# A change to a kernel

A Trainium2 kernel in Tile. Each change is traced through the code before it is run; then its result is given, and at the end why.

## The inputs

From the reference program:

~~~python
D_MODEL = 2048
BATCH = 1
SEQ = 512
DEPTH = 1
CHUNK = 64
HEAD_DIM = 128
N_HEADS_SB = 8
N_HEADS_FOX = 8
W_SB = N_HEADS_SB * HEAD_DIM
W_FOX = N_HEADS_FOX * HEAD_DIM
MIX_WIDTH = W_SB + W_FOX
IN_COLS = 3 * W_SB + 3 * W_FOX + N_HEADS_FOX
D_FF = 4 * D_MODEL
Q_BLOCK = 128
EPS = 1e-6
kernel_name = "hybrid_stickbreaking_fox_block"
_drawn_inputs = setup_inputs
def setup_inputs(seed: int = 0) -> dict:
    key = jax.random.key(seed)
    ks = jax.random.split(key, 12)
    f32 = jnp.float32
    x = jax.random.normal(ks[0], (BATCH, SEQ, D_MODEL), f32)
    g_attn = 1.0 + 0.05 * jax.random.normal(ks[1], (DEPTH, D_MODEL), f32)
    w_in = jax.random.normal(ks[2], (DEPTH, D_MODEL, IN_COLS), f32) * D_MODEL ** -0.5
    b_f = jax.random.uniform(ks[3], (DEPTH, N_HEADS_FOX), f32, 1.0, 4.0)
    g_out_sb = 1.0 + 0.05 * jax.random.normal(ks[4], (DEPTH, W_SB), f32)
    g_out_fox = 1.0 + 0.05 * jax.random.normal(ks[5], (DEPTH, W_FOX), f32)
    w_out = jax.random.normal(ks[6], (DEPTH, MIX_WIDTH, D_MODEL), f32) * MIX_WIDTH ** -0.5
    g_mlp = 1.0 + 0.05 * jax.random.normal(ks[7], (DEPTH, D_MODEL), f32)
    w_up = jax.random.normal(ks[8], (DEPTH, D_MODEL, D_FF), f32) * D_MODEL ** -0.5
    w_down = jax.random.normal(ks[9], (DEPTH, D_FF, D_MODEL), f32) * D_FF ** -0.5
    g_final = 1.0 + 0.05 * jax.random.normal(ks[10], (D_MODEL,), f32)
    return {"x": x, "g_attn": g_attn, "w_in": w_in, "b_f": b_f,
            "g_out_sb": g_out_sb, "g_out_fox": g_out_fox, "w_out": w_out,
            "g_mlp": g_mlp, "w_up": w_up, "w_down": w_down, "g_final": g_final}
def setup_inputs(seed=0):
    import zlib
    import numpy as np
    out = dict(_drawn_inputs(seed))
    spreads = {}
    factors = {}
    for name, (base, spread) in spreads.items():
        noise = np.random.default_rng([zlib.crc32(name.encode()), seed]).standard_normal(out[name].shape)
        drawn = base * np.exp(spread * noise) if base else spread * noise
        out[name] = __import__('jax').numpy.asarray(drawn.astype(out[name].dtype))
    for name, factor in factors.items():
        out[name] = (out[name] * factor).astype(out[name].dtype)
    return out
~~~

## The kernel

This version passes the check below.

~~~python
from contextlib import ExitStack
import concourse.bass as bass
import concourse.tile as tile
from concourse import mybir
from concourse._compat import with_exitstack
from concourse.masks import make_identity
F32 = mybir.dt.float32
F32R = mybir.dt.float32r
AF = mybir.ActivationFunctionType
ALU = mybir.AluOpType
PSUM = bass.MemoryType.PSUM
P = 128
NT = 512
TB = NT // P
D = 2048
KC = D // P
NH = 8
DFF = 4 * D
EPS = 1e-6
SCALE = P ** -0.5
NEG = -1.0e30
WSB = NH * P
O1 = 6 * WSB
NU = DFF // P // 2
OFF_Q = [896, 1024, 512, 0]
OFF_T = [0, 512, 1024, 896]
@with_exitstack
def block_kernel(ctx, tc, x, g_attn, w_in, b_f, g_out_sb, g_out_fox, w_out, g_mlp, w_up, w_down, g_final, y):
    nc = tc.nc
    pe, act, dve, pool, sp = nc.tensor, nc.scalar, nc.vector, nc.gpsimd, nc.sync
    x = x[0]
    y = y[0]
    w_in, w_out, w_up, w_down = w_in[0], w_out[0], w_up[0], w_down[0]
    cp = ctx.enter_context(tc.tile_pool(name="const", bufs=1))
    wp = ctx.enter_context(tc.tile_pool(name="w", bufs=3))
    cp.tile([P, 96], F32, name="pad0")
    pad = ctx.enter_context(tc.tile_pool(name="pad", bufs=1, side="right"))
    pad.tile([P, 120], F32, name="pad2")
    up_cm = tc.tile_pool(name="u", bufs=1, side="right")
    up = up_cm.__enter__()
    dp = ctx.enter_context(tc.tile_pool(name="dp", bufs=1, space=bass.MemoryType.DRAM))
    acc_cm = tc.tile_pool(name="acc", bufs=4, space=PSUM)
    acc = acc_cm.__enter__()
    lows = [None]
    def split(hi, lo, src, scale=None):
        if scale is None:
            ins = act.copy(hi, src)
            lows[0] = dve.tensor_tensor(lo, src, hi.bitcast(F32), op=ALU.subtract)
        else:
            ins = act.mul(hi, src, scale)
            dve.scalar_tensor_tensor(lo, src, scale, hi.bitcast(F32), op0=ALU.mult, op1=ALU.subtract)
        return ins
    more_parts, turn = [], [0]
    def hi_lo(n):
        turn[0] += 1
        i = turn[0] % (3 + len(more_parts))
        if i >= 3:
            return [w[:, :n] for w in more_parts[i - 3]()]
        return [wp.tile([P, 2 * NT], F32R, tag=f"w{c}", name=f"w{c}")[:, :n] for c in "hl"]
    def load_w(src, a, b):
        raw = wp.tile([P, a, b], F32, tag="wraw", name="wraw")
        src = src if isinstance(src, list) else [src]
        for i, r in enumerate(src):
            n = b // len(src)
            sp.dma_start(raw[:, :, i * n:(i + 1) * n], r)
        out = []
        per = min(a, 2 * NT // b)
        for i in range(0, a, per):
            hi, lo = (w.rearrange("p (a b) -> p a b", a=per) for w in hi_lo(per * b))
            split(hi, lo, raw[:, i:i + per, :])
            out += [(hi[:, j, :], lo[:, j, :]) for j in range(per)]
        return out
    def mm3(out, sh, sl, mh, ml, first, last):
        pe.matmul(out, sh, mh, start=first, stop=False, skip_group_check=True)
        pe.matmul(out, sh, ml, start=False, stop=False, skip_group_check=True)
        pe.matmul(out, sl, mh, start=False, stop=last, skip_group_check=True)
    def rsqrt(out, v, a, b):
        act.activation(a, v, AF.Ln)
        act.activation(a, a, AF.Exp, scale=-0.5)
        dve.scalar_tensor_tensor(b, a, -0.5, v, op0=ALU.mult, op1=ALU.mult)
        dve.tensor_tensor(b, b, a, op=ALU.mult)
        dve.scalar_tensor_tensor(out, b, 1.5, a, op0=ALU.add, op1=ALU.mult)
    def row_rstd(ss, name):
        v = cp.tile([P, TB], F32, name=name + "v")
        dve.tensor_reduce(v, ss, axis=mybir.AxisListType.X, op=ALU.add)
        dve.tensor_scalar(v, v, 1.0 / D, EPS, op0=ALU.mult, op1=ALU.add)
        a = cp.tile([P, TB], F32, name=name + "a")
        b = cp.tile([P, TB], F32, name=name + "b")
        rsqrt(v, v, a, b)
        return v
    def along_free(trp, r, wide):
        for t in range(TB):
            dve.tensor_copy(wide[:, t * P:(t + 1) * P], r[:, t:t + 1].to_broadcast([P, P]))
        ps = trp.tile([P, NT], F32, tag="tr", name="trb")
        for t in range(TB):
            pe.transpose(ps[:, t * P:(t + 1) * P], wide[:, t * P:(t + 1) * P], ident)
        return ps
    def u_tile(c):
        return tuple(up.tile([P, NT], F32R, tag=f"u{p}{c}", name=f"u{p}") for p in "hl")
    ident = cp.tile([P, P], F32, name="ident")
    make_identity(nc, ident)
    g_rows = cp.tile([KC, P], F32, name="g_rows")
    act.dma_start(g_rows, g_attn[0].rearrange("(h p) -> h p", p=P))
    act.preload_act_table_set("natural_log_exp_and_others")
    g_in = cp.tile([P, KC], F32, name="g_in")
    g_rest = cp.tile([P, KC + 2 * NH], F32, name="g_rest")
    g_up, g_sb, g_fx = g_rest[:, :KC], g_rest[:, KC:KC + NH], g_rest[:, KC + NH:]
    bf = cp.tile([P, NH], F32, name="bf")
    cp.tile([P, 16], F32, name="pad1")
    ss1 = cp.tile([P, TB, 4], F32, name="ss1")[:, :, :2]
    ss2 = cp.tile([P, TB, 4], F32, name="ss2")
    ss3 = cp.tile([P, TB, 4], F32, name="ss3")
    mixp_cm = tc.tile_pool(name="mix", bufs=1, side="right")
    mixp = mixp_cm.__enter__()
    mixed = mixp.tile([P, 2 * NH, NT], F32, name="mixed")
    with (
        tc.tile_pool(name="hp", bufs=1) as hp,
        tc.tile_pool(name="att", bufs=1, side="right") as at,
    ):
        utri = at.tile([P, P], F32R, name="utri")
        onesr = at.tile([P, P], F32R, name="onesr")
        hH = hp.tile([P, KC, NT], F32R, name="hH")
        hL = hp.tile([P, KC, NT], F32R, name="hL")
        xq = x.rearrange("(t p) c -> p t c", p=P)
        def transpose_x(k, trp):
            c, i = divmod(k, 4)
            ps = trp.tile([P, NT], F32, tag="tr", name="tr")
            for t in range(TB):
                pe.transpose(ps[:, t * P:(t + 1) * P], mixed[:, 4 * c + t, i * P:(i + 1) * P], ident)
            return split(hH[:, k, :], hL[:, k, :], ps, g_in[:, k:k + 1])
        def accumulate_v(c0, m, steps, prepare=None, more=None):
            per = NT // m
            banks = [acc.tile([P, NT], F32, tag="acc", name="accv") for _ in range(2 if more is not None else TB // per)]
            if more is not None:
                banks += [more.tile([P, NT], F32, tag="more", name="accm") for _ in range(2)]
            ps = [banks[t // per][:, t % per * m:(t % per + 1) * m] for t in range(TB)]
            k1 = 0
            for step in steps:
                k0, k1 = k1, k1 + step
                if prepare is not None:
                    prepare(k0, step)
                w = load_w([w_in[k0 * P:(k0 + step) * P, c:c + m // len(c0)].rearrange("(a p) c -> p a c", p=P) for c in c0],
                           step, m)
                for t in range(TB):
                    ts = slice(t * P, (t + 1) * P)
                    for i in range(step):
                        k = k0 + i
                        mm3(ps[t], hH[:, k, ts], hL[:, k, ts], *w[i], k == 0 and t % per == 0, k == KC - 1)
            return ps
        def take_v(ps, pairs=1):
            vs = [tuple(at.tile([P, TB, 2 * P], F32R, tag=f"v{c}", name=f"v{c}", bufs=3) for c in "hl") for _ in range(pairs)]
            for t in range(TB):
                for i, (vh, vl) in enumerate(vs):
                    split(vh[:, t, :], vl[:, t, :], ps[t][:, i * 2 * P:(i + 1) * 2 * P], r1[:, t:t + 1])
            return vs
        def project_q(c0, c, rb):
            ps = acc.tile([P, NT], F32, tag="acc", name="accq")
            step = 8
            for k0 in range(0, KC, step):
                w = load_w(w_in[k0 * P:(k0 + step) * P, c0:c0 + P].rearrange("(a p) c -> p a c", p=P), step, P)
                for i in range(step):
                    k = k0 + i
                    mm3(ps, *w[i], hH[:, k, :], hL[:, k, :], k == 0, k == KC - 1)
            f = at.tile([P, NT], F32, tag="uh4", name="qf")
            dve.tensor_tensor(f, ps, rb, op=ALU.mult)
            hi, lo = u_tile(c)
            split(hi, lo, f)
            return hi, lo
        def wide(name, dt=F32):
            return at.tile([P, 1280], dt, tag=name, name=name)
        def scores(q, k):
            s = atp.tile([P, 1536], F32, tag="s", name="s")
            for i in (3, 2, 0, 1):
                n = (i + 1) * P
                qs = slice(i * P, (i + 1) * P)
                mm3(s[:, OFF_Q[i]:OFF_Q[i] + n], q[0][:, qs], q[1][:, qs], k[0][:, :n], k[1][:, :n], i != 0, True)
            return s[:, :1280]
        def rows(w):
            return [w[:, OFF_Q[i]:OFF_Q[i] + (i + 1) * P] for i in range(TB)]
        def causal(w, op, fill):
            for d, n in ((w[:, P:1280].rearrange("p (a b) -> p a b", b=384)[:, :, 256:], 3), (w[:, 896:1024], 1)):
                pool.affine_select(out=d, in_=d, compare_op=op, fill=fill, base=0,
                                   pattern=[[0, n], [-1, P]] if n > 1 else [[-1, P]], channel_multiplier=1)
        def weigh(h, v, hc, w, gv, left=2):
            pt = atp.tile([P, 1536], F32, tag="s", name="pt")
            with ExitStack() as after:
                for i in range(TB)[::-1]:
                    for j in range(i + 1):
                        ins = pe.transpose(pt[:, OFF_T[j] + (i - j) * P:OFF_T[j] + (i - j + 1) * P],
                                           w[:, OFF_Q[i] + j * P:OFF_Q[i] + (j + 1) * P], ident)
                        if (i, j) == (TB - 1, 0):
                            after.enter_context(tc.issue_after(ins.ins))
            ph, pl = wide("ph", F32R), wide("pl", F32R)
            split(ph, pl, pt[:, :1280])
            hs = slice(hc * P, (hc + 1) * P)
            if left == 0:
                oq = atp.tile([P, 1536], F32, tag="s", name="oq")
                o, q = oq[:, :NT], oq[:, NT:2 * NT]
            else:
                o, q = atp.tile([P, NT], F32, tag="o", name="o"), None
            for j in range(TB):
                n = NT - j * P
                js = slice(OFF_T[j], OFF_T[j] + n)
                mm3(o[:, j * P:], v[0][:, j, hs], v[1][:, j, hs], ph[:, js], pl[:, js], j == 0, j == TB - 1)
            if left == 0:
                os_, ra = (at.tile([P, NT], F32, name=f"{c}_last") for c in ("os", "ra"))
            else:
                os_ = at.tile([P, NT], F32, tag="ul4", name="os")
                ra = at.tile([P, NT], F32, tag="uh5", name="ra")
            if left == 1:
                n1 = at.tile([P, 2 * NT], F32, tag="vh", name="n1", bufs=3)
                n2 = at.tile([P, 2 * NT], F32R, tag="vl", name="n2", bufs=3)
            else:
                n1, n2 = wide("ph"), wide("pl", F32R)
            sq, va = n1[:, :NT], n1[:, NT:2 * NT]
            sh, sl = n2[:, :NT], n2[:, NT:2 * NT]
            act.copy(os_, o)
            dve.tensor_tensor(sq, os_, os_, op=ALU.mult)
            split(sh, sl, sq)
            if q is None:
                q = atp.tile([P, NT], F32, tag="o", name="ssq")
            pe.matmul(q, onesr, sh, start=True, stop=False)
            pe.matmul(q, onesr, sl, start=False, stop=True)
            dve.tensor_scalar(va, q, 1.0 / P, EPS, op0=ALU.mult, op1=ALU.add)
            rsqrt(va, va, ra, sq)
            dve.scalar_tensor_tensor(mixed[:, h, :], os_, gv, va, op0=ALU.mult, op1=ALU.mult)
        def attend_sb(h, v, hc, q, k):
            s = scores(q, k)
            w = wide("w")
            act.activation(w, s, AF.Abs)
            act.activation(w, w, AF.Exp, scale=-1.0)
            act.activation(w, w, AF.Ln, bias=1.0)
            dve.scalar_tensor_tensor(w, s, 0.0, w, op0=ALU.max, op1=ALU.add)
            causal(w, ALU.is_gt, 0.0)
            for r in rows(w):
                dve.tensor_tensor_scan(r[:, ::-1], r[:, ::-1], r[:, ::-1], 0.0, op0=ALU.add, op1=ALU.max)
            dve.tensor_tensor(w, s, w, op=ALU.subtract)
            act.activation(w, w, AF.Exp)
            causal(w, ALU.is_gt, 0.0)
            weigh(h, v, hc, w, g_sb[:, h:h + 1], NH - 1 - h)
        def attend_fox(h, v, hc, q, k):
            ck = atp.tile([P, NT], F32, tag="o", name="ck")
            pe.matmul(ck, nsel[:, h, :], ckT, start=True, stop=True)
            cb = at.tile([P, NT], F32, tag="ul5", name="cb")
            act.copy(cb, ck)
            s = scores(q, k)
            w = wide("w")
            for i, r in enumerate(rows(s)):
                dve.scalar_tensor_tensor(rows(w)[i], r, cq[:, i, h:h + 1], cb[:, :(i + 1) * P], op0=ALU.add, op1=ALU.add)
            causal(w, ALU.is_ge, NEG)
            ml = at.tile([P, P], F32, tag="ml", name="ml")
            mx, l = ml[:, :TB], ml[:, 16:16 + TB]
            for i, r in enumerate(rows(w)):
                dve.tensor_reduce(mx[:, i:i + 1], r, axis=mybir.AxisListType.X, op=ALU.max)
            dve.tensor_scalar(mx, mx, -1.0, None, op0=ALU.mult)
            for i, r in enumerate(rows(w)):
                act.activation(r, r, AF.Exp, bias=mx[:, i:i + 1], accum_out=l[:, i:i + 1])
            dve.reciprocal(l, l)
            for i, r in enumerate(rows(w)):
                dve.tensor_scalar(r, r, l[:, i:i + 1], None, op0=ALU.mult)
            weigh(NH + h, v, hc, w, g_fx[:, h:h + 1])
        o0 = 3 * WSB
        order = [NH + h for h in (6, 7, 0, 1, 2, 3, 4, 5)] + list(range(NH))
        def v_columns(h):
            return 2 * WSB + h * P if h < NH else o0 + 2 * WSB + (h - NH) * P
        with tc.tile_pool(name="tr0", bufs=2, space=PSUM) as trp:
            def columns(out, v, n):
                ps = trp.tile([P, NT], F32, tag="tr", name="trg")
                pe.transpose(ps[:, :n], v, ident[:n, :n])
                dve.tensor_copy(out, ps[:, :n])
            def column_vectors(out, *rows):
                n = sum(r.shape[0] for r in rows)
                v = at.tile([n, P], F32, tag="rows", name="rows")
                i = 0
                for r in rows:
                    act.dma_start(v[i:i + r.shape[0], :], r)
                    i += r.shape[0]
                columns(out, v, n)
            X_AT = {0: 1, 1: 1, 2: 2, 4: 2, 6: 2, 8: 4, 12: 4}
            xb = mixed.rearrange("p (c t) n -> p c t n", t=TB)
            def prepare(k, step):
                if k in X_AT:
                    c, i = divmod(k, 4)
                    sp.dma_start(mixed[:, 4 * c:4 * c + 4, i * P:(i + X_AT[k]) * P], xq[:, :, k * P:(k + X_AT[k]) * P])
                if k == 0:
                    columns(g_in, g_rows, KC)
                for j in range(k, k + step):
                    last = transpose_x(j, trp)
                    if j >= KC // 2:
                        for t in range(TB):
                            for c in (0, 2):
                                if j == (KC // 2 + t if c == 0 else KC - 1):
                                    with tc.issue_after(last.ins):
                                        junk = wide("ph")[:, :2 * NT].rearrange("p (a b) -> p a b", a=2)
                                        act.activation(junk, xb[:, c:c + 2, t, :], AF.Square,
                                                       accum_out=ss1[:, t, c // 2:c // 2 + 1])
            ps = accumulate_v([v_columns(order[0])], 2 * P + NH, [1, 1] + [2] * 7, prepare, trp)
            column_vectors(g_rest, *(g[0].rearrange("(h p) -> h p", p=P) for g in (g_mlp, g_out_sb, g_out_fox)))
            act.dma_start(bf, b_f.to_broadcast([P, NH]))
            r1 = row_rstd(ss1, "r1")
            psr = along_free(trp, r1, at.tile([P, NT], F32, tag="uh4", name="rw"))
            rb = at.tile([P, NT], F32, name="rb")
            rbq = at.tile([P, NT], F32, name="rbq")
            act.copy(rb, psr)
            act.mul(rbq, psr, SCALE)
            s = at.tile([P, P], F32, tag="uh5", name="tri")
            pool.memset(s, 0.0)
            pool.affine_select(out=s, in_=s, compare_op=ALU.is_gt, fill=1.0, base=0, pattern=[[-1, P]], channel_multiplier=1)
            dve.tensor_copy(utri, s)
            one = at.tile([P, P], F32, tag="ul5", name="one")
            pool.memset(one, 1.0)
            dve.tensor_copy(onesr, one)
            nsel = at.tile([P, NH, P], F32R, name="nsel")
            sel = wide("w")[:, :NH * P].rearrange("p (a b) -> p a b", a=NH)
            pool.memset(sel, 0.0)
            for shift in (0, NH):
                pool.affine_select(out=sel, in_=sel, compare_op=ALU.not_equal, fill=-1.0, base=-shift,
                                   pattern=[[-1, NH], [0, P]], channel_multiplier=1)
            dve.tensor_copy(nsel, sel)
        with tc.tile_pool(name="attp", bufs=1, space=PSUM) as atp:
            fl = at.tile([P, TB, NH], F32, name="fl")
            chl = at.tile([P, TB, P], F32, name="chl")
            pool.memset(chl, 0.0)
            cr = at.tile([P, TB, NH], F32R, name="cr")
            cq = at.tile([P, TB, NH], F32, name="cq")
            lf = at.tile([P, TB, 2 * NH], F32R, name="lf")
            fe = at.tile([P, TB, NH], F32, name="fe")
            for t in range(TB):
                dve.scalar_tensor_tensor(fl[:, t, :], ps[t][:, 2 * P:], r1[:, t:t + 1], bf, op0=ALU.mult, op1=ALU.add)
            vs = take_v(ps)
            act.activation(fe, fl, AF.Abs)
            act.activation(fe, fe, AF.Exp, scale=-1.0)
            act.activation(fe, fe, AF.Ln, bias=1.0)
            dve.scalar_tensor_tensor(fl, fl, 0.0, fe, op0=ALU.min, op1=ALU.subtract)
            split(lf[:, :, :NH], lf[:, :, NH:], fl)
            cps = atp.tile([P, TB, 2 * NH], F32, tag="o", name="cps")
            for t in range(TB):
                for i in range(t + 1):
                    pe.matmul(cps[:, t, :], utri if i == t else onesr, lf[:, i, :], start=(t == 0 and i == 0),
                              stop=(i == t), skip_group_check=True)
            act.copy(cq, cps[:, :, :NH])
            dve.tensor_tensor(cq, cq, cps[:, :, NH:], op=ALU.add)
            act.copy(cr, cq)
            dve.tensor_copy(chl[:, :, :NH], cr.bitcast(F32))
            dve.tensor_tensor(chl[:, :, NH:2 * NH], cq, cr.bitcast(F32), op=ALU.subtract)
            cT = atp.tile([P, NT], F32, tag="o", name="cT")
            for t in range(TB):
                pe.transpose(cT[:, t * P:(t + 1) * P], chl[:, t, :], ident)
            ckT = at.tile([P, NT], F32R, name="ckT")
            act.copy(ckT, cT)
            for n in range(0, 2 * NH, 2):
                def project(i):
                    h = order[n + i]
                    e = (o0 if h >= NH else 0) + h % NH * P
                    return project_q(e, 2 * i, rbq), project_q(e + WSB, 2 * i + 1, rb)
                def attend(i, qk):
                    h = order[n + i]
                    with tc.high_priority():
                        (attend_fox if h >= NH else attend_sb)(h % NH, v, i, *qk)
                qk = [project(0), project(1)]
                if n == 2 * NH - 2:
                    vs = take_v(accumulate_v([v_columns(order[n])], 2 * P, [4] * 4))
                elif n % 4 == 2:
                    c = [v_columns(order[n + i]) for i in (0, 2)]
                    vs = take_v(accumulate_v(c[:1] if c[1] == c[0] + 2 * P else c, 4 * P, [2] * 8), 2)
                v = vs.pop(0)
                for i in range(2):
                    attend(i, qk[i])
    form = ctx.enter_context(tc.tile_pool(name="form", bufs=1, reuse_waits="tile"))
    F = {p: tuple(form.tile([P, KC // 2, 2 * P], F32R, tag=f"f{c}{p}", name=f"f{c}{p}") for c in "hl") for p in range(1, 8)}
    sm = ctx.enter_context(tc.tile_pool(name="sm", bufs=2, reuse_waits="tile"))
    xp_cm = tc.tile_pool(name="xp", bufs=1, reuse_waits="tile")
    xp = xp_cm.__enter__()
    trp_cm = tc.tile_pool(name="tr1", bufs=4, space=PSUM, reuse_waits="tile")
    trp = trp_cm.__enter__()
    xd = [dp.tile([P, TB, NT], F32, name=f"xd{n}") for n in range(4)]
    def a_form(p, c, out, s=None, sums=False):
        a11, a21, a12, a22 = (c[:, :, i, j:j + 2 * P] for i in range(2) for j in (0, 2 * P))
        s = a22 if s is None else s
        if p == 5:
            dve.tensor_tensor(s, a21, a22, op=ALU.subtract if sums else ALU.add)
        if p == 6:
            dve.tensor_tensor(s, s, a11, op=ALU.subtract)
        if p == 7:
            dve.tensor_tensor(a21, a11, a21, op=ALU.subtract)
        if p == 3:
            dve.tensor_tensor(a12, a12, s, op=ALU.add if sums else ALU.subtract)
        split(*out, {1: a11, 2: a12, 5: s, 6: s, 4: a22, 7: a21, 3: a12}[p])
    A_ORDER = (1, 4, 5, 6, 2, 7, 3)
    for n in range(4):
        ns = slice(n * NT, (n + 1) * NT)
        ps = [acc.tile([P, NT], F32, tag="acc", name="acco") for _ in range(TB)]
        x2 = xp.tile([P, TB, NT], F32, tag="x2", name="x2")
        for k0 in range(0, 2 * NH, 2):
            e0 = order[k0]
            w = load_w(w_out[e0 * P:(e0 + 2) * P, ns].rearrange("(a p) c -> p a c", p=P), 2, NT)
            ms = []
            for i in range(2):
                ms.append(u_tile((k0 + i) % 4))
                split(*ms[i], mixed[:, e0 + i, :])
            if k0 == 4:
                sp.dma_start(x2, xq[:, :, ns])
            for t in range(TB):
                ts = slice(t * P, (t + 1) * P)
                for i in range(2):
                    mm3(ps[t], ms[i][0][:, ts], ms[i][1][:, ts], *w[i], k0 + i == 0, k0 + i == 2 * NH - 1)
        for t in range(TB):
            dve.tensor_tensor(x2[:, t, :], x2[:, t, :], ps[t], op=ALU.add)
        hr = xp.tile([P, 2, 2, NT], F32, tag="hr", name="hr")
        for i in range(4):
            tr = trp.tile([P, NT], F32, tag="tr", name="tr1")
            for t in ((TB - 1, *range(TB - 1)) if n < 3 else range(TB)):
                with ExitStack() as after:
                    if n < 3 and (i, t) != (0, TB - 1):
                        after.enter_context(tc.issue_after(first_turn.ins))
                    turn_ = pe.transpose(tr[:, t * P:(t + 1) * P], x2[:, t, i * P:(i + 1) * P], ident)
                if i == 0 and t == TB - 1:
                    first_turn = turn_
            k = 4 * n + i
            act.mul(hr[:, i // 2, i % 2, :], tr, g_up[:, k:k + 1])
        sp.dma_start(xd[n], x2)
        s12 = xp.tile([P, 2, 2 * P], F32, tag="s12", name="s12")
        for p in (1, 5, 6, 2, 7, 4, 3):
            if n == 3 and p == 4:
                break
            a_form(p, hr, [f[:, 2 * n:2 * n + 2, :] for f in F[p]], s12, True)
        for t in range(TB):
            junk = xp.tile([P, NT], F32, tag="junk", name="junk")
            act.activation(junk, x2[:, t, :], AF.Square, accum_out=ss2[:, t, n:n + 1])
    mixp_cm.__exit__(None, None, None)
    up_cm.__exit__(None, None, None)
    trp_cm.__exit__(None, None, None)
    acc_cm.__exit__(None, None, None)
    rw = ctx.enter_context(tc.tile_pool(name="rw", bufs=5, side="right", reuse_waits="tile"))
    ups_cm = tc.tile_pool(name="ups", bufs=2, space=PSUM, reuse_waits="tile")
    ups = ups_cm.__enter__()
    mps_cm = tc.tile_pool(name="mps", bufs=1, space=PSUM, side="right", reuse_waits="tile")
    mps = mps_cm.__enter__()
    M1 = [mps.tile([P, 2, NT], F32, name="m1_0")]
    GROUPS = [(0, 3), (3, 3)] + [(u, 4) for u in range(6, NU - 2, 4)]
    ufd, at_unit = {}, {}
    for u0, n in GROUPS:
        ufd[u0, n] = {p: dp.tile([P, 2, n, 2 * P], F32, name=f"ufd{p}_{u0}") for p in range(1, 8)}
        for j in range(n):
            at_unit[u0 + j] = (u0, n), j
    usd = [dp.tile([P, 2, 2, NT], F32, name=f"usd{u}") for u in range(2)]
    def add_dma(out, src):
        for h in (slice(0, KC // 4), slice(KC // 4, KC // 2)):
            pool.dma_start(out[:, h, :], src[:, h, :], accum_op=ALU.add)
    class Unit:
        def __init__(self, u):
            self.u = u
            cols = slice(2 * u * P, 2 * (u + 1) * P)
            rows_ = w_up.rearrange("(a i p) f -> i p a f", i=2, p=P)
            self.w12 = rows_[0][:, :, (2 * u + 1) * P:2 * (u + 1) * P]
            if u == 0:
                self.b = [[wp.tile([P, KC // 2, P], F32, tag="wraw", name="wq") for _ in range(2)] for _ in range(1)]
                for j in range(2):
                    sp.dma_start(self.b[0][j], rows_[0][:, :, j * P:(j + 1) * P])
            else:
                self.b = []
            for i in range(len(self.b), 2):
                raw = rw.tile([P, KC // 2, 2 * P], F32, tag="rw", name="wu")
                sp.dma_start(raw, rows_[i][:, :, cols])
                self.b.append([raw[:, :, j * P:(j + 1) * P] for j in range(2)])
            self.A, self.B, self.C = (ups.tile([P, NT], F32, tag=c, name=f"ps{c}")[:, :2 * P] for c in "abc")
        def product(self, p):
            if p == 2:
                if self.u % 2 == 0:
                    hidden[0] = sg[0].tile([P, 2, 2, NT], F32, tag="c", name="c", bufs=2)
                self.pair = hidden[0]
                self.c = hidden[0][:, self.u % 2]
            (b11, b12), (b21, b22) = self.b
            if p == 5:
                add_dma(b11, self.w12)
            if p == 6:
                dve.tensor_tensor(b11, b22, b11, op=ALU.add)
            if p == 4:
                dve.tensor_tensor(b21, b21, b11, op=ALU.add)
            if p == 7:
                add_dma(b12, b22)
            hi, lo = (w.rearrange("p (a b) -> p a b", b=P) for w in hi_lo(2 * NT))
            split(hi, lo, {1: b11, 2: b21, 5: b11, 6: b11, 4: b21, 7: b12, 3: b22}[p])
            ps = {1: self.A, 6: self.A, 7: self.A, 4: self.A, 2: self.B, 5: self.C, 3: self.C}[p]
            for a in range(KC // 2):
                mm3(ps, hi[:, a, :], lo[:, a, :], F[p][0][:, a, :], F[p][1][:, a, :], a == 0 and p in (1, 2, 5), a == KC // 2 - 1)
            t1, t2 = slice(0, 2 * P), slice(2 * P, NT)
            if p in (1, 6, 7):
                self.m = sm.tile([P, 2 * P], F32, tag="m6" if p == 6 else "m", name=f"s{p}", bufs=2 if p == 6 else 1)
                act.copy(self.m, self.A)
                if p == 6:
                    self.m6 = self.m
                if p == 1:
                    self.m1 = self.m
            if p == 7:
                dve.tensor_tensor(self.c[:, 1, t2], self.C, self.m, op=ALU.subtract)
            if p == 2:
                dve.tensor_tensor(self.c[:, 0, t1], self.m1, self.B, op=ALU.add)
            if p == 4:
                act.copy(self.c[:, 0, t2], self.A)
            if p == 3:
                dve.tensor_tensor(self.c[:, 1, t1], self.C, self.m6, op=ALU.subtract)
                act.activation(self.c, self.c, AF.Relu)
                act.activation(self.c, self.c, AF.Square)
    def store_form(p, c, u):
        st = wp.tile([P, 2, 2, 2 * P], F32R, tag="wraw", name="st")
        a_form(p, c, (st[:, 0], st[:, 1]))
        (g0, j0), (g1, j1) = (at_unit[u + i] for i in range(2))
        if g0 == g1:
            sp.dma_start(ufd[g0][p][:, :, j0:j0 + 2, :], st.bitcast(F32))
        else:
            for i, (g, j) in enumerate(((g0, j0), (g1, j1))):
                sp.dma_start(ufd[g][p][:, :, j, :], st[:, :, i, :].bitcast(F32))
    def store_last(u, h):
        st = wp.tile([P, 2, NT], F32R, tag="wraw", name="su")
        split(st[:, 0], st[:, 1], hidden[0][:, u, h])
        sp.dma_start(usd[u][:, :, h, :], st.bitcast(F32))
    ORDER = (1, 5, 2, 6, 3, 7, 4)
    UF_AT = dict(zip(ORDER, (1, 5, 6, 2, 7, 4, 3)))
    SUM_AT = dict(zip(ORDER[1:], (1, 5, 6, 2, 7, 4)))
    QUADS = [[2, 3], [4, 7]]
    M, uf = {}, {}
    def x2(t, n):
        return M[QUADS[t // 2][n // 2]][:, t % 2, n % 2, :]
    def load_uf(p, group):
        uf[p] = form.tile([P, 2, group[1], 2 * P], F32R, tag=f"fh{UF_AT[p]}", name=f"uf{p}")
        sp.dma_start(uf[p].bitcast(F32), ufd[group][p])
    def load_b(group, db):
        u0, n = group
        rows_ = w_down[2 * u0 * P:2 * (u0 + n) * P].rearrange("(u s p) c -> s p u c", s=2, p=P)
        b = []
        for s in range(2):
            for j in range(2):
                t_ = rw.tile([P, n, NT], F32, tag="rw", name="wd")
                c0 = j * 2 * NT + db * NT
                sp.dma_start(t_, rows_[s][:, :, c0:c0 + NT])
                b.append(t_)
        return b
    def second(p, b, db, n, first):
        b11, b12, b21, b22 = b
        if p == 5:
            dve.tensor_tensor(b11, b12, b11, op=ALU.subtract)
        if p == 6:
            dve.tensor_tensor(b11, b22, b11, op=ALU.subtract)
        if p == 4:
            dve.tensor_tensor(b21, b21, b11, op=ALU.subtract)
        if p == 7:
            dve.tensor_tensor(b12, b22, b12, op=ALU.subtract)
        src = {1: b11, 2: b21, 5: b11, 6: b11, 4: b21, 7: b12, 3: b22}[p]
        ps = M1[db] if p == 1 else dps.tile([P, 2, NT], F32, tag="dps", name="accd")
        for u0 in range(0, n, 2):
            m = min(2, n - u0)
            hi, lo = (w.rearrange("p (a b) -> p a b", a=m) for w in hi_lo(m * NT))
            split(hi, lo, src[:, u0:u0 + m, :])
            for t in range(2):
                ts = slice(t * P, (t + 1) * P)
                for u in range(m):
                    mm3(ps[:, t, :], uf[p][:, 0, u0 + u, ts], uf[p][:, 1, u0 + u, ts], hi[:, u, :], lo[:, u, :],
                        u0 + u == 0 and (first or p != 1), u0 + u == n - 1)
        if p == 1:
            return
        if first:
            if p not in M:
                M[p] = form.tile([P, 2, 2, NT], F32, tag=f"fl{SUM_AT[p]}", name=f"m{p}")
            act.copy(M[p][:, :, db, :], ps)
        else:
            dve.tensor_tensor(M[p][:, :, db, :], M[p][:, :, db, :], ps, op=ALU.add)
    def add_residual(p, db):
        t0, j = {2: (0, 0), 3: (0, 1), 4: (1, 0), 7: (1, 1)}[p]
        r = wp.tile([P, 2, NT], F32, tag="wraw", name="xr")
        sp.dma_start(r, xd[2 * j + db][:, 2 * t0:2 * t0 + 2, :])
        for t in range(2):
            act.mul(r[:, t], r[:, t], v2[:, 2 * t0 + t:2 * t0 + t + 1])
        dve.tensor_tensor(M[p][:, :, db, :], M[p][:, :, db, :], r, op=ALU.add)
        if p == 7:
            dve.tensor_tensor(M[4][:, :, db, :], M[4][:, :, db, :], r, op=ALU.subtract)
    v2 = cp.tile([P, TB], F32, name="v2")
    dve.tensor_reduce(v2, ss2, axis=mybir.AxisListType.X, op=ALU.add)
    dve.tensor_scalar(v2, v2, 1.0 / D, EPS, op0=ALU.mult, op1=ALU.add)
    ev = cp.tile([P, TB], F32, name="ev")
    dve.scalar_tensor_tensor(ev, v2, EPS, v2, op0=ALU.mult, op1=ALU.mult)
    def parts_at(pool_, tag):
        t_ = pool_.tile([P, 2, 2 * NT], F32R, tag=tag, name="wx")
        return [t_[:, 0], t_[:, 1]]
    hidden = {}
    todo, sg = [], []
    old = None
    for u in range(NU + 1):
        new = Unit(u) if u < NU else None
        if u == NU - 1:
            for p in ORDER:
                load_uf(p, GROUPS[0])
            b_first = load_b(GROUPS[0], 0)
        if new is None:
            second(1, b_first, 0, GROUPS[0][1], True)
        for i, (who, p) in enumerate(((new, 1), (old, 4), (new, 5), (new, 6), (old, 3), (new, 2), (new, 7))):
            if who is None:
                continue
            who.product(p)
            if u == 0 and p == 6:
                for q in (4, 3):
                    a_form(q, hr, [f[:, 6:, :] for f in F[q]], s12, True)
                xp_cm.__exit__(None, None, None)
                hx = ctx.enter_context(tc.tile_pool(name="hx", bufs=1, reuse_waits="tile"))
                more_parts.append(lambda: parts_at(hx, "hx"))
                sg_cm = tc.tile_pool(name="sg", bufs=1, reuse_waits="tile")
                sg.append(sg_cm.__enter__())
            if todo and i in (0, 2, 4, 5):
                store_form(*todo.pop(0))
            if p == 3 and who.u % 2 == 1 and who.u < NU - 2:
                todo += [(q, who.pair, who.u - 1) for q in A_ORDER]
        old = new
    ups_cm.__exit__(None, None, None)
    mps2_cm = tc.tile_pool(name="mps2", bufs=1, space=PSUM, side="right", reuse_waits="tile")
    M1.append(mps2_cm.__enter__().tile([P, 2, NT], F32, name="m1_1"))
    dps_cm = tc.tile_pool(name="dps", bufs=2, space=PSUM, reuse_waits="tile")
    dps = dps_cm.__enter__()
    more_parts.append(lambda: parts_at(form, "fl3"))
    ws, us = {}, [None, None]
    def last_weights(n, at_):
        raw = rw.tile([P, 4, NT], F32, tag="rw", name="wl")
        f = 2 * (NU - 2)
        sp.dma_start(raw, w_down[f * P:(f + 4) * P, n * NT:(n + 1) * NT].rearrange("(a p) c -> p a c", p=P))
        for u in range(2):
            t_ = at_[u]([P, 2, 2, NT], f"ws{n}_{u}")
            ws[n, u] = (t_[:, 0], t_[:, 1])
            split(t_[:, 0], t_[:, 1], raw[:, 2 * u:2 * u + 2, :])
    def in_form(p):
        return lambda shape, name: form.tile(shape, F32R, tag=f"fh{UF_AT[p]}", name=name)
    def last_hidden(u, *tiles):
        us[u] = []
        for i in range(2):
            t_ = tiles[i]([P, 2, NT], f"us{u}_{i}")
            sp.dma_start(t_.bitcast(F32), usd[u][:, :, i, :])
            us[u].append((t_[:, 0], t_[:, 1]))
    jobs = [lambda a=a: store_form(*a) for a in todo] + [lambda u=u, h=h: store_last(u, h) for u in range(2) for h in range(2)]
    pieces = [(p, db) for db in range(2) for p in (2, 3, 7, 4)]
    spare = None
    for g, group in enumerate(GROUPS):
        last = g == len(GROUPS) - 1
        for db in range(2):
            if last and db == 1:
                in_w = lambda shape, name: wp.tile(shape, F32R, tag="wraw", name=name)
                last_hidden(0, in_w, in_w)
                last_weights(0, [lambda shape, name, i=i: spare.tile(shape, F32R, name=name) for i in range(2)])
            b = b_first if g + db == 0 else load_b(group, db)
            for i, p in enumerate(ORDER):
                if g + db + i:
                    second(p, b, db, group[1], g == 0)
                if db == 1 and not last:
                    load_uf(p, GROUPS[g + 1])
                if g == 1 and jobs and i % 2 == 0:
                    jobs.pop(0)()
                if g > 1 and pieces and i == 2:
                    add_residual(*pieces.pop(0))
        if g == 1:
            sg_cm.__exit__(None, None, None)
            spare = ctx.enter_context(tc.tile_pool(name="spare", bufs=1, reuse_waits="tile"))
    last_low = lows[0]
    both = form.tile([P, 2, 2, NT], F32R, tag=f"fh{UF_AT[1]}", name="us1")
    last_hidden(1, *(lambda shape, name, i=i: both[:, i] for i in range(2)))
    def closing(db, *sums):
        for o, a, b_ in sums:
            dve.tensor_tensor(*(M1[db] if i == 1 else M[i][:, :, db, :] for i in (o, a, b_)), op=ALU.add)
    def last_product(t, n, pool_, tag):
        ts = slice(t * P, (t + 1) * P)
        ps = pool_.tile([P, NT], F32, tag=tag, name="acce")
        for i in range(4):
            wh, wl = ws[n, i // 2]
            mm3(ps, *(h[:, ts] for h in us[i // 2][i % 2]), wh[:, i % 2, :], wl[:, i % 2, :], i == 0, i == 3)
        ins = dve.tensor_tensor(x2(t, n), x2(t, n), ps, op=ALU.add)
        junk = spare.tile([P, NT], F32, tag="junk", name="junk3")
        act.activation(junk, x2(t, n), AF.Square, accum_out=ss3[:, t, n:n + 1])
        if (t, n) != (TB - 1, 3):
            pool.tensor_tensor(x2(t, n), x2(t, n), gf[:, n * NT:(n + 1) * NT], op=ALU.mult)
        return ins
    def last_row(t):
        v, a, b_ = (cp.tile([P, 1], F32, name=f"{c}3{t}") for c in "vab")
        dve.tensor_reduce(v, ss3[:, t, :], axis=mybir.AxisListType.X, op=ALU.add)
        dve.tensor_scalar(v, v, 1.0 / D, ev[:, t:t + 1], op0=ALU.mult, op1=ALU.add)
        act.activation(a, v, AF.Ln)
        act.activation(a, a, AF.Exp, scale=-0.5)
        dve.tensor_scalar(b_, a, v, a, op0=ALU.mult, op1=ALU.mult)
        dve.tensor_scalar(b_, b_, -0.5, 1.5, op0=ALU.mult, op1=ALU.add)
        dve.tensor_scalar(v, b_, a, None, op0=ALU.mult)
        rows_ = y[t * P:(t + 1) * P]
        if t < TB - 1:
            for i, q in enumerate((sp, act)):
                m = M[QUADS[t // 2][i]][:, t % 2]
                if t < 2:
                    act.mul(m, m, v)
                else:
                    dve.tensor_scalar(m, m, v, None, op0=ALU.mult)
                q.dma_start(rows_[:, i * 2 * NT:(i + 1) * 2 * NT].rearrange("p (a b) -> p a b", a=2), m)
        else:
            act.mul(x2(t, 0), x2(t, 0), v)
            dve.scalar_tensor_tensor(x2(t, 3), x2(t, 3), v, gf[:, 3 * NT:], op0=ALU.mult, op1=ALU.mult)
            act.mul(x2(t, 1), x2(t, 1), v)
            dve.tensor_scalar(x2(t, 2), x2(t, 2), v, None, op0=ALU.mult)
            for n, q in ((0, sp), (3, act), (2, sp), (1, act)):
                q.dma_start(rows_[:, n * NT:(n + 1) * NT], x2(t, n))
    with tc.issue_after(last_low.ins):
        last_weights(1, [in_form(5), in_form(2)])
        for db in range(2):
            closing(db, (2, 2, 1), (6, 6, 1))
        for n in (2, 3):
            closing(n - 2, (3, 3, 6), (3, 3, 5))
            last_weights(n, [in_form(6), in_form(3)] if n == 2 else [in_form(7), in_form(4)])
    dps_cm.__exit__(None, None, None)
    mps2_cm.__exit__(None, None, None)
    mps_cm.__exit__(None, None, None)
    tps = ctx.enter_context(tc.tile_pool(name="tps", bufs=4, space=PSUM, reuse_waits="tile"))
    acc = ctx.enter_context(tc.tile_pool(name="acc2", bufs=4, space=PSUM, reuse_waits="tile"))
    gf = form.tile([P, D], F32, tag="fl3", name="gf")
    sp.dma_start(gf, g_final.unsqueeze(0).to_broadcast([P, D]))
    banks = [(tps, "tps"), (acc, "acc")]
    for n in range(4):
        for t in range(2):
            last_product(t, n, *banks[n % 2])
    for db in range(2):
        closing(db, (7, 7, 6), (4, 4, 7), (7, 7, 5))
    for t in range(2):
        last_row(t)
    for t in range(2, TB):
        for n in range(4):
            ins = last_product(t, n, *banks[n % 2])
        with tc.issue_after(ins.ins):
            last_row(t)
_INS = ["x", "g_attn", "w_in", "b_f", "g_out_sb", "g_out_fox", "w_out", "g_mlp", "w_up", "w_down", "g_final"]
_OUTS = [((1, 512, 2048), "float32")]
def kernel(**inputs):
    import numpy as _np
    import concourse.bacc as _bacc
    import concourse.tile as _tile
    from concourse import mybir as _mybir
    from concourse.bass_utils import run_bass_kernel_spmd as _run
    nc = _bacc.Bacc("TRN2", target_bir_lowering=False, num_devices=1, dynamic_dma_scratch_size=2048)
    arrays, args = {}, []
    for name in _INS:
        a = _np.ascontiguousarray(inputs[name])
        arrays[f"in_{name}_dram"] = a
        args.append(nc.dram_tensor(f"in_{name}_dram", a.shape, _mybir.dt.from_np(a.dtype), kind="ExternalInput").ap())
    for i, (shape, dtype) in enumerate(_OUTS):
        dt = _mybir.dt.from_np(_np.dtype(dtype))
        args.append(nc.dram_tensor(f"out_{i}_dram", shape, dt, kind="ExternalOutput").ap())
    with _tile.TileContext(nc, schedule_with_timeline_sim=True) as tc:
        block_kernel(tc, *args)
    r = _run(nc, [arrays], core_ids=[0])
    got = tuple(r.results[0][f"out_{i}_dram"] for i in range(len(_OUTS)))
    return got[0]
~~~

## The check

Each version is built for the chip and then run in the instruction-level simulator with its race detector on. The run must end, and the outputs must be finite and agree with the reference within bounds. A version can fail by a data race, a semaphore race, a deadlock, NaN or inf, wrong values, a read of memory that it has not written, or a refusal by the build. The simulator fills memory that was never written with NaN and refuses most reads of bytes that still belong to an earlier tile. Tile gives a tile its slot at its first write; tiles of one tag take their slots in the order in which the code first writes them, while other ready work may be reordered; a deadlock over slots is found when the kernel is built.

## Change 1, to the kernel above

~~~diff
--- before.py
+++ after.py
@@ -367,7 +367,10 @@
                 for i in range(2):
                     attend(i, qk[i])
     form = ctx.enter_context(tc.tile_pool(name="form", bufs=1, reuse_waits="tile"))
-    F = {p: tuple(form.tile([P, KC // 2, 2 * P], F32R, tag=f"f{c}{p}", name=f"f{c}{p}") for c in "hl") for p in range(1, 8)}
+    F = {p: tuple(form.tile([P, KC // 4, 2, 2 * P], F32R, tag=f"f{c}{p}", name=f"f{c}{p}") for c in "hl") for p in range(1, 8)}
+    def form_parts(p, n):
+        pair = F[p][n // 2][:, 2 * (n % 2):2 * (n % 2) + 2]
+        return pair[:, :, 0, :], pair[:, :, 1, :]
     sm = ctx.enter_context(tc.tile_pool(name="sm", bufs=2, reuse_waits="tile"))
     xp_cm = tc.tile_pool(name="xp", bufs=1, reuse_waits="tile")
     xp = xp_cm.__enter__()
@@ -423,15 +426,16 @@
         for p in (1, 5, 6, 2, 7, 4, 3):
             if n == 3 and p == 4:
                 break
-            a_form(p, hr, [f[:, 2 * n:2 * n + 2, :] for f in F[p]], s12, True)
+            a_form(p, hr, form_parts(p, n), s12, True)
         for t in range(TB):
-            junk = xp.tile([P, NT], F32, tag="junk", name="junk")
-            act.activation(junk, x2[:, t, :], AF.Square, accum_out=ss2[:, t, n:n + 1])
+            act.activation(x2[:, t, :], x2[:, t, :], AF.Square, accum_out=ss2[:, t, n:n + 1])
     mixp_cm.__exit__(None, None, None)
     up_cm.__exit__(None, None, None)
     trp_cm.__exit__(None, None, None)
     acc_cm.__exit__(None, None, None)
     rw = ctx.enter_context(tc.tile_pool(name="rw", bufs=5, side="right", reuse_waits="tile"))
+    sr_cm = tc.tile_pool(name="sr", bufs=2, side="right", reuse_waits="tile")
+    sr = sr_cm.__enter__()
     ups_cm = tc.tile_pool(name="ups", bufs=2, space=PSUM, reuse_waits="tile")
     ups = ups_cm.__enter__()
     mps_cm = tc.tile_pool(name="mps", bufs=1, space=PSUM, side="right", reuse_waits="tile")
@@ -463,7 +467,7 @@
                 raw = rw.tile([P, KC // 2, 2 * P], F32, tag="rw", name="wu")
                 sp.dma_start(raw, rows_[i][:, :, cols])
                 self.b.append([raw[:, :, j * P:(j + 1) * P] for j in range(2)])
-            self.A, self.B, self.C = (ups.tile([P, NT], F32, tag=c, name=f"ps{c}")[:, :2 * P] for c in "abc")
+            self.A, self.B, self.C = (ups.tile([P, NT], F32, tag=c, name=f"ps{c}") for c in "abc")
         def product(self, p):
             if p == 2:
                 if self.u % 2 == 0:
@@ -483,23 +487,31 @@
             split(hi, lo, {1: b11, 2: b21, 5: b11, 6: b11, 4: b21, 7: b12, 3: b22}[p])
             ps = {1: self.A, 6: self.A, 7: self.A, 4: self.A, 2: self.B, 5: self.C, 3: self.C}[p]
             for a in range(KC // 2):
-                mm3(ps, hi[:, a, :], lo[:, a, :], F[p][0][:, a, :], F[p][1][:, a, :], a == 0 and p in (1, 2, 5), a == KC // 2 - 1)
+                both = F[p][a // 4][:, a % 4].rearrange("p s c -> p (s c)")
+                pe.matmul(ps, hi[:, a, :], both, start=a == 0 and p in (1, 2, 5), stop=False, skip_group_check=True)
+                pe.matmul(ps[:, :2 * P], lo[:, a, :], both[:, :2 * P], start=False, stop=a == KC // 2 - 1, skip_group_check=True)
             t1, t2 = slice(0, 2 * P), slice(2 * P, NT)
             if p in (1, 6, 7):
-                self.m = sm.tile([P, 2 * P], F32, tag="m6" if p == 6 else "m", name=f"s{p}", bufs=2 if p == 6 else 1)
+                self.m = (sr if p == 6 else sm).tile([P, NT], F32, tag="m", name=f"s{p}", bufs=2 if p == 6 else 1)
                 act.copy(self.m, self.A)
                 if p == 6:
                     self.m6 = self.m
                 if p == 1:
                     self.m1 = self.m
+            def sums(out, m):
+                dve.tensor_tensor(out, m[:, t1], m[:, t2], op=ALU.add)
             if p == 7:
-                dve.tensor_tensor(self.c[:, 1, t2], self.C, self.m, op=ALU.subtract)
+                dve.tensor_tensor(self.m, self.C, self.m, op=ALU.subtract)
+                sums(self.c[:, 1, t2], self.m)
             if p == 2:
-                dve.tensor_tensor(self.c[:, 0, t1], self.m1, self.B, op=ALU.add)
+                dve.tensor_tensor(self.m1, self.m1, self.B, op=ALU.add)
+                sums(self.c[:, 0, t1], self.m1)
             if p == 4:
-                act.copy(self.c[:, 0, t2], self.A)
+                act.copy(self.c[:, 0, t2], self.A[:, t1])
+                dve.tensor_tensor(self.c[:, 0, t2], self.c[:, 0, t2], self.A[:, t2], op=ALU.add)
             if p == 3:
-                dve.tensor_tensor(self.c[:, 1, t1], self.C, self.m6, op=ALU.subtract)
+                dve.tensor_tensor(self.m6, self.C, self.m6, op=ALU.subtract)
+                sums(self.c[:, 1, t1], self.m6)
                 act.activation(self.c, self.c, AF.Relu)
                 act.activation(self.c, self.c, AF.Square)
     def store_form(p, c, u):
@@ -599,7 +611,7 @@
             who.product(p)
             if u == 0 and p == 6:
                 for q in (4, 3):
-                    a_form(q, hr, [f[:, 6:, :] for f in F[q]], s12, True)
+                    a_form(q, hr, form_parts(q, 3), s12, True)
                 xp_cm.__exit__(None, None, None)
                 hx = ctx.enter_context(tc.tile_pool(name="hx", bufs=1, reuse_waits="tile"))
                 more_parts.append(lambda: parts_at(hx, "hx"))
@@ -611,6 +623,7 @@
                 todo += [(q, who.pair, who.u - 1) for q in A_ORDER]
         old = new
     ups_cm.__exit__(None, None, None)
+    sr_cm.__exit__(None, None, None)
     mps2_cm = tc.tile_pool(name="mps2", bufs=1, space=PSUM, side="right", reuse_waits="tile")
     M1.append(mps2_cm.__enter__().tile([P, 2, NT], F32, name="m1_1"))
     dps_cm = tc.tile_pool(name="dps", bufs=2, space=PSUM, reuse_waits="tile")
~~~

### Trace

1. The hunks in order.
 - F tiles become `[P, 4, 2, 256]`, two per p under tags `fh{p}`/`fl{p}`; `form_parts(p, n)` gives hi and lo views.
 - The n loop calls `form_parts`; the Square now writes over `x2`, and xp tag `junk` goes.
 - Pool `sr` opens on the right (SBUF).
 - `A, B, C` become whole 512-column banks.
 - The product runs two matmuls per chunk instead of three. `m` tiles widen to `[P, NT]`, p=6 moves to `sr`, and `sums` folds the halves.
 - `a_form(q, hr, form_parts(q, 3))` in unit 0; `sr_cm.__exit__` after `ups`.

2. F indexing. n=0 gives `F[p][0][:, 0:2]`, n=1 `F[p][0][:, 2:4]`, n=2 `F[p][1][:, 0:2]`, n=3 `F[p][1][:, 2:4]`. So chunk a=2n+i sits in tile a//4 at row a%4, which is what `F[p][a // 4][:, a % 4]` reads: a=0 is tile 0 row 0, a=3 tile 0 row 3, a=7 tile 1 row 3. Each view is `[P, 2, 256]`, matching `a11` and the rest. Are all 8 chunks written before they are read? For p in (1,5,6,2,7) n=3 comes from the loop. For 4 and 3 it comes from the unit 0 block after product 6, and products 4 and 3 of unit 0 run in iteration 1. All bytes have writers.

3. View legality. The hi view steps 512 elements between chunks, dim 0 intact. `split` already takes strided F32R views with a bitcast (`lf[:, :, :NH]`). `both` merges (s c), which is contiguous, 512 moving columns. That meets the 512 maximum and the one-bank output of 2 KiB.

4. Arithmetic. Left half: hi·Fh + lo·Fh; right half: hi·Fl. Their sum is the old three-term product. A collects 1, 6, 7, 4 in both halves; C collects 5 then 3; B holds 2. At p=7, `C - m` then the fold equals old C−s7. At p=3, C−m6 likewise; p=2 is m1+B. At p=4 the copy of `A[:, t1]` is followed by the add of `A[:, t2]`. Signs and quadrants match the old code.

5. PSUM bits. For p=1, a=0 the hi matmul has start and covers all 512 columns, so the bank's bits are cleared and then set everywhere. The lo matmul adds onto 256 of them. p=6 has start False and adds to both halves. Does a right half that never receives `stop` matter? The Trainium skill's PSUM page says the last-matmul flag has no observable effect. In `weigh`, moreover, stop is set only for j=3 on `o[:, 384:]`, yet all of `o` is read, with the same `skip_group_check`. No read meets unwritten columns.

6. Engine operands. `tensor_tensor(self.m, self.C, self.m)` has one PSUM input, as do the m1+B, m6 and p=4 adds. The vector page's zero result for two PSUM tensor inputs is not met, because `sums` reads two halves of an SBUF copy. The p=4 scalar-engine and vector-engine reads of A share a bank, but the vector add reads `c` that the copy wrote, so they are ordered.

7. Slots of `m`. In sm (bufs=1): u's p=1 tile lives until p=2's `sums`; p=7's tile follows and ends at its own `sums`; next comes u+1's p=1. Writing order is 1, 7, 1, 7, and each release needs nothing after the next first write. In sr (bufs=2): m6 of u is written before old product 3 reads m6 of u−1; u+1's m6 needs the slot of u−1, released in iteration u. Unit 0 takes slot 0, unit 1 slot 1, unit 2 slot 0 after iteration 1's product 3. The last unit's product 3 runs in the u=NU pass, before sr closes. No slot cycle appears.

8. `c` coverage. p=2 writes (0,t1), p=7 (1,t2), p=4 (0,t2), p=3 (1,t1), then Relu over all. Product 3 runs after 4 in iteration u+1, so every quarter is present.

9. Square in place. `act.activation(x2[:, t, :], x2[:, t, :], ...)` now overwrites what `sp.dma_start(xd[n], x2)` and the transposes read. Could xd receive squares? The DMA is traced first, so the write is a tracked write-after-read and waits for its completion. Next n's load into x2 already had to wait for both. Chain: xd DMA, Square, next x2 load; acyclic. The residual still gets the right x2, and `ss2` is unchanged.

10. Space, bytes per partition, small tiles rounded to 32. const 2432, w 36864, pad 480, form 14·8192=114688: 154464.
 - Output projection: before, + u 16384 + mixed 32768 + sm 3072 + xp 20480 = 227168, which passed. After: sm 2048, xp 18432, giving 224096.
 - Unit phase with hx 8192, sg 16384, rw 40960, sr 4096: 154464+2048+24576+40960+4096 = 226144.
 That is below the 227168 the passing kernel already held (224 KiB less the 2048 scratch would be 227328). With xp in place of hx and sg it is 220000.
 Later spare (18432) replaces sg: left top 156032+8192+18432 = 182656. sr would begin at about 227328−480−40960−4096 = 181792, so an open sr would collide; `sr_cm.__exit__` runs before spare opens.

11. Reuse of bytes. sr lies in the old `mixed` range. Its first write is m6 of unit 0, after mixed's last readers by pool reuse tracking. spare's writes over sr come after the m6 reads, tracked in the same way.

12. Later users of form slots. `uf` takes `fh{...}` and `M` takes `fl{...}`, 8192 bytes as before. Formerly both halves of F[p] were read through the final product p; now tile 0 serves chunks 0–3 and tile 1 chunks 4–7, still read in that product. No tag is released later than before, so the early-traced `load_uf` waits on the same products.

13. PSUM count: ups 6 banks, mps 2, as before, since the tiles were already `[P, NT]`.

14. Weighing. No fault was found. The riskiest new access is the right-half accumulation read through `m[:, t2]`, closed by the hi matmul covering all 512 columns under `start`. The tight point is 226144 bytes, closed by the larger earlier peak. The forecast is a pass, with residual doubt over scheduling and fragmentation.

Verdict before the run: it passes the check (chance of passing: 90 in 100).

### Result

The version passed the check. It also gave the right result on a Trainium2 chip.

## Why change 1 passed

A near version was refused by the build:

~~~text
ValueError: Not enough space for pool "spare" with 18 kb per partition, max_allocated=0 in MemoryType.SB. There was 17 kb per partition left
  Pool allocated at kernel.py:669
  line 758, in kernel: block_kernel(tc, *args)
~~~

From that version to this one:

~~~diff
--- before.py
+++ after.py
@@ -435,5 +435,6 @@
     acc_cm.__exit__(None, None, None)
     rw = ctx.enter_context(tc.tile_pool(name="rw", bufs=5, side="right", reuse_waits="tile"))
-    sr = ctx.enter_context(tc.tile_pool(name="sr", bufs=2, side="right", reuse_waits="tile"))
+    sr_cm = tc.tile_pool(name="sr", bufs=2, side="right", reuse_waits="tile")
+    sr = sr_cm.__enter__()
     ups_cm = tc.tile_pool(name="ups", bufs=2, space=PSUM, reuse_waits="tile")
     ups = ups_cm.__enter__()
@@ -623,4 +624,5 @@
         old = new
     ups_cm.__exit__(None, None, None)
+    sr_cm.__exit__(None, None, None)
     mps2_cm = tc.tile_pool(name="mps2", bufs=1, space=PSUM, side="right", reuse_waits="tile")
     M1.append(mps2_cm.__enter__().tile([P, 2, NT], F32, name="m1_1"))
~~~

Space on SBUF is where this could most easily have broken. The change puts p=6's `m` tiles in the new right-side pool `sr`, two slots of 2048 bytes, 4096 per partition. `sr_cm.__exit__(None, None, None)` after `ups_cm.__exit__` gives those bytes back before `spare` opens.

The near version opened `sr` with `ctx.enter_context`, so it stayed open to the end of the kernel. Recount at `spare`, with a limit of about 227328 bytes inferred as 224 KiB less the 2048 scratch:
- left: const 2432, w 36864, form 114688, sm 2048, hx 8192, together 164224;
- right: pad 480, rw 40960, sr 4096, together 45536.

That leaves about 17,500 bytes, the message's "17 kb". `spare` needs 18432, its "18 kb": two 8192-byte weight tiles and 2048 for `junk`. The shortfall is about 1 kb. With `sr` closed, about 21,500 are free and about 3,000 remain.

The close is safe: the last unit's product 3, the last reader of `m6`, is traced before it, and `sr` is then the top SBUF pool on the right. The deciding rule, that a pool must fit between the open pools, comes from the message.

The widened sums hold because the `hi` matmul writes all 512 columns, and no vector instruction takes more than one PSUM input: `sums` folds halves that lie in SBUF, and p=4 copies one half of `A` out before it adds the other.

The trace in hindsight. The forecast was right. Step 10 decided it: it placed `spare` at 182656 against an open `sr` at about 181792, which is the near version's refusal, about 1 kb short, and named the exit that prevents it. Step 6 is wrong only in its source: the zero result for two PSUM tensor inputs stands on the PSUM page, not on the vector page; the rule and its use hold. The limit of about 227328 was inferred in step 10; the message's 17 kb agrees with it roughly. The run settles step 14's doubt over scheduling and fragmentation, and step 9's in-place Square. The chip run gave the right result as well.

To carry over. When a change adds a pool, add up in bytes every later pool opening against the pools still open on both sides, and check that the new pool is closed after its last reader and before the opening that needs its bytes.
